# A change to a kernel

A Trainium2 kernel in Tile for eight cores. Each change is traced through the code before it is run; then its result is given, and at the end why.

## The inputs

From the reference program:

~~~python
D_MODEL = 1024
BATCH = 1
SEQ = 1024
DEPTH = 2
GRID_W = 64
CTX_LEN = 256
EPS = 1e-6
ROPE_BASE = 10000.0
Q_BLOCK = 128
MLA_HEADS = 8
MLA_NOPE = 64
MLA_ROPE = 32
MLA_V = 64
Q_LORA = 256
KV_LORA = 128
MLA_WIDTH = MLA_HEADS * MLA_V
LRU_HEADS = 4
LRU_WIDTH = 256
LRU_BLOCK = LRU_WIDTH // LRU_HEADS
CONV_W = 4
LRU_C = 8.0
SGU_GROUPS = 4
SGU_WIDTH = 256
SGU_GROUP_DIM = SGU_WIDTH // SGU_GROUPS
CHUNK = 128
MIX_WIDTH = MLA_WIDTH + LRU_WIDTH + SGU_WIDTH
IN_SIZES = (Q_LORA, KV_LORA, MLA_ROPE, LRU_WIDTH, LRU_WIDTH, SGU_WIDTH, SGU_WIDTH)
IN_WIDTH = sum(IN_SIZES)
IN_SPLITS = tuple(int(s) for s in np.cumsum(IN_SIZES)[:-1])
D_FF_RAW = -(-8 * D_MODEL // 3)
D_FF = (D_FF_RAW + 255) // 256 * 256
kernel_name = 'hybrid_mla_rglru_sgu_dit_block'
F32 = jnp.float32
~~~

The reference program's inputs, by name, type and shape, before any split over the cores:

~~~text
x: bfloat16 [1, 1024, 1024]
c: bfloat16 [1, 1024]
ctx: bfloat16 [1, 256, 1024]
c_ctx: bfloat16 [1024]
norm1: bfloat16 [2, 1024]
norm2: bfloat16 [2, 1024]
w_ada: bfloat16 [2, 1024, 6144]
b_ada: bfloat16 [2, 6144]
w_in: bfloat16 [2, 1024, 1440]
q_a_norm: bfloat16 [2, 256]
w_q_b: bfloat16 [2, 256, 768]
kv_a_norm: bfloat16 [2, 128]
w_kv_b: bfloat16 [2, 128, 1024]
conv_w: bfloat16 [2, 4, 256]
conv_b: bfloat16 [2, 256]
lru_w_r: bfloat16 [2, 2, 4, 64, 64]
lru_b_r: bfloat16 [2, 2, 256]
lru_w_i: bfloat16 [2, 2, 4, 64, 64]
lru_b_i: bfloat16 [2, 2, 256]
lru_lam: bfloat16 [2, 2, 256]
sgu_norm: bfloat16 [2, 256]
sgu_w: bfloat16 [2, 4, 128, 128]
sgu_b: bfloat16 [2, 4, 128]
out_norm: bfloat16 [2, 1024]
w_out: bfloat16 [2, 1024, 1024]
w_ffn_in: bfloat16 [2, 1024, 5632]
w_ffn_out: bfloat16 [2, 2816, 1024]
final_norm: bfloat16 [1024]
~~~

## The kernel

This version passes the check below. Parts that the changes do not touch are left out, as marked.

~~~python
import numpy as np
import concourse.bass as bass
from concourse import mybir
F32 = mybir.dt.float32
BF = mybir.dt.bfloat16
HF = mybir.dt.float16
AF = mybir.ActivationFunctionType
OP = mybir.AluOpType
AX = mybir.AxisListType
CORES = ("core_a", "core_b", "hbm")
EPS = 1e-6
NC_ = 32
NX = 128
T = NC_ + NX
CONVW = 163
def input_shard_spec():
    return {
        "x": (None, CORES, None),
        "w_ada": (None, None, CORES),
        "b_ada": (None, CORES),
    }
def _rope_tables():
    half = 16
    t = np.arange(1024)
    row = (t // 64).astype(np.float32)
    col = (t % 64).astype(np.float32)
    freq = (10000.0 ** (-np.arange(0, half, 2, dtype=np.float32) / half)).astype(np.float32)
    ar = row[:, None] * freq
    ac = col[:, None] * freq
    ang = np.concatenate([ar, ar, ac, ac], axis=-1).astype(np.float32)
    return np.ascontiguousarray(np.stack([np.cos(ang).T, np.sin(ang).T], axis=1)).astype(np.float32)
def kernel(tc, ins, outs):
# ... lines 33 to 35 left out
    pid = nc.partition_id()
    rope_d = nc.inline_tensor(_rope_tables(), name="rope_tab")
    id_d = nc.inline_tensor(np.eye(128, dtype=np.float32), name="ident_tab")
# ... lines 39 to 42 left out
    const = pool("const")
    wts = pool("wts")
    chunks = pool("chunks", 14)
    act = pool("act")
    rot = pool("rot", 2)
    rot3 = pool("rot3", 3)
    ps = es.enter_context(tc.psum_pool(name="ps", bufs=4))
    ps2 = es.enter_context(tc.psum_pool(name="ps2", bufs=2))
    ident_f = const.tile([128, 128], F32, name="ident_f")
    nc.scalar.dma_start(out=ident_f[:], in_=id_d[:, :])
    vec0 = const.tile([28, 128], BF, name="vec0")
    nc.scalar.dma_start(out=vec0[0:8, :], in_=ins["c"][:, :].rearrange("o (n p) -> (o n) p", p=128))
    nc.scalar.dma_start(out=vec0[8:16, :], in_=ins["c_ctx"][:].rearrange("(n p) -> n p", p=128))
    bada = const.tile([1, 2, 768], BF, name="bada")
    xin = act.tile([128, 1024], BF, name="xin", tag="att")
    nc.sync.dma_start(out=xin[:], in_=ins["x"][0, :, :])
    cin = act.tile([32, 1024], BF, name="cin", tag="attc")
    nc.sync.dma_start(out=cin[:], in_=ins["ctx"][0, bass.ds(pid * 32, 32), :])
    nc.scalar.dma_start(out=bada[:], in_=ins["b_ada"][:, :].rearrange("(o l) f -> o l f", o=1))
    wada = []
    for l in range(2):
        wa = []
        for q in range(3):
            ch = chunks.tile([128, 8, 256], BF, name="fin_t", tag="fin")
            nc.sync.dma_start(out=ch[:], in_=ins["w_ada"][l, :, 256 * q:256 * (q + 1)].rearrange("(k p) f -> p k f", p=128))
            wa.append(ch)
        wada.append(wa)
        if l == 0:
            cch = act.tile([128, 1024], BF, name="cch", tag="asq")
            nc.sync.dma_start(out=cch[:], in_=ins["ctx"][0, bass.ds((pid // 4) * 128, 128), :])
    vecs = const.tile([110, 128], BF, name="vecs")
    col = {}
    r = 0
    for name, n in (("norm1", 8), ("norm2", 8), ("out_norm", 8), ("q_a_norm", 2), ("kv_a_norm", 1),
                    ("conv_w", 8), ("conv_b", 2), ("lru_b_r", 4), ("lru_b_i", 4), ("lru_lam", 4), ("sgu_norm", 2)):
        ap = ins[name]
        if len(ap.shape) == 3:
            src = ap[:, :, :].rearrange("l a (n p) -> (l a n) p", p=128)
        else:
            src = ap[:, :].rearrange("l (n p) -> (l n) p", p=128)
        nc.scalar.dma_start(out=vecs[r:r + 2 * n, :], in_=src)
        for l in range(2):
            col[name, l] = r + l * n
        r += 2 * n
    nc.scalar.dma_start(out=vecs[r:r + 8, :], in_=ins["final_norm"][:].rearrange("(n p) -> n p", p=128))
    col["final_norm", 0] = r
    ropet = const.tile([96, 2, T], F32, name="ropet")
    nc.scalar.dma_start(out=ropet[64:96, :, NC_:], in_=rope_d[:, :, bass.ds(pid * 128, 128)])
    nc.vector.memset(ropet[64:96, 0:1, 0:NC_], 1.0)
    nc.vector.memset(ropet[64:96, 1:2, 0:NC_], 0.0)
    def load_weights(l):
        w = {}
        w["in"] = {}
        for c0, c1 in ((256, 416), (416, 672), (0, 256), (672, 928), (928, 1184), (1184, 1440)):
            ch = chunks.tile([128, 8, c1 - c0], BF, name="win_t", tag="fin")
            nc.sync.dma_start(out=ch[:], in_=ins["w_in"][l, :, c0:c1].rearrange("(k p) f -> p k f", p=128))
            for c in range(c0, c1, 32):
                w["in"][c] = (ch, c - c0)
        w["q"] = wts.tile([128, 2, 768], BF, name="w_q_t", tag="w_q")
        nc.sync.dma_start(out=w["q"][:], in_=ins["w_q_b"][l, :, :].rearrange("(k p) f -> p k f", p=128))
        w["kv"] = wts.tile([128, 1024], BF, name="w_kv_t", tag="w_kv")
        nc.sync.dma_start(out=w["kv"][:], in_=ins["w_kv_b"][l, :, :])
        w["sg"] = wts.tile([128, 4, 128], BF, name="w_sg_t", tag="w_sg")
        nc.sync.dma_start(out=w["sg"][:], in_=ins["sgu_w"][l, :, :, :].rearrange("g p q -> p g q"))
        bd = wts.tile([128, 2, 2, 2, 128], BF, name="bd_t", tag="bd")
        nc.gpsimd.memset(bd[:], 0.0)
        for gi, nm in enumerate(("lru_w_r", "lru_w_i")):
            for hf in range(2):
                for d in range(2):
                    nc.sync.dma_start(
                        out=bd[64 * hf:64 * hf + 64, gi, d, :, 64 * hf:64 * hf + 64],
                        in_=ins[nm][l, d, :, :, :].rearrange("(t f) i j -> f i t j", f=2)[hf],
                    )
        w["bd"] = bd
        bsb = wts.tile([128, 2, 128], BF, name="bsb_t", tag="bsb")
        for g in range(4):
            nc.sync.dma_start(
                out=bsb[64 * (g % 2):64 * (g % 2) + 64, g // 2, :],
                in_=ins["sgu_b"][l, g:g + 1, :].to_broadcast([64, 128]),
            )
        w["bsb"] = bsb
        w["out"] = []
        for j in (3, 2, 0, 1):
            ch = chunks.tile([128, 2, 1024], BF, name="wo_t", tag="fin")
            nc.sync.dma_start(out=ch[:], in_=ins["w_out"][l, 256 * j:256 * (j + 1), :].rearrange("(k p) f -> p k f", p=128))
            w["out"].append((j, ch))
        w["out"] = dict(w["out"])
        w["fin"] = []
        for j in range(11):
            pair = []
            for hlf in range(2):
                ch = chunks.tile([128, 8, 256], BF, name="fin_t", tag="fin")
                nc.sync.dma_start(
                    out=ch[:],
                    in_=ins["w_ffn_in"][l, :, 2816 * hlf + 256 * j:2816 * hlf + 256 * (j + 1)].rearrange("(k p) f -> p k f", p=128),
                )
                pair.append(ch)
            w["fin"].append(pair)
        w["fout"] = []
        for j in range(11):
            fo = chunks.tile([128, 2, 1024], BF, name="fout_t", tag="fin")
            nc.sync.dma_start(out=fo[:], in_=ins["w_ffn_out"][l, 256 * j:256 * (j + 1), :].rearrange("(k p) f -> p k f", p=128))
            w["fout"].append(fo)
        return w
    ident_b = const.tile([128, 128], BF, name="ident_b")
    nc.vector.tensor_copy(ident_b[:], ident_f[:])
    ident_h = const.tile([128, 128], HF, name="ident_h")
    nc.vector.tensor_copy(ident_h[:], ident_f[:])
    epst = const.tile([128, 1], F32, name="epst")
    nc.vector.memset(epst[:], EPS)
    set_a = lambda: nc.scalar.preload_act_table_set("natural_log_exp_and_others")
    two = const.tile([128, 1], F32, name="two")
    nc.vector.memset(two[:], 2.0)
    mhalf = const.tile([128, 4], F32, name="mhalf")
    nc.vector.memset(mhalf[:], -0.5)
    ones = {}
    for dim in (1024, 512, 256, 128):
        o = const.tile([128, 128], BF, name=f"ones{dim}")
        nc.gpsimd.memset(o[:], 1.0 / dim)
        ones[dim] = o
    cps = ps.tile([128, 16], BF, name="cps", tag="mm")
    nc.tensor.transpose(cps[:], vec0[0:16, :], ident_b[0:16, 0:16])
    csil = const.tile([128, 8, 2], HF, name="csil")
    nc.scalar.activation(csil[:].rearrange("p k w -> p w k"), cps[:].rearrange("p (w k) -> p w k", w=2), AF.Silu)
    one2 = const.tile([1, 2], HF, name="one2")
    nc.vector.memset(one2[:], 1.0)
    colv = const.tile([128, 110], F32, name="colv")
    vps = ps.tile([128, 110], BF, name="vps", tag="mm")
    nc.tensor.transpose(vps[:], vecs[:], ident_b[0:110, 0:110])
    nc.vector.tensor_copy(colv[:], vps[:])
    def C(name, l, i=0):
        k = col[name, l] + i
        return colv[:, k:k + 1]
    mods = []
    def modulation(l):
        mine = act.tile([2, 768], HF, name="ada_mine", tag="ptc")
        every = act.tile([2, 8, 768], HF, name="ada_every", tag="ga")
        for f in range(3):
            aps = ps.tile([2, 256], F32, name="aps", tag="mm")
            for k in range(8):
                nc.tensor.matmul(aps[:], csil[:, k, :], wada[l][f][:, k, :], start=(k == 0), stop=False)
            nc.tensor.matmul(aps[:], one2[:], bada[:, l, 256 * f:256 * (f + 1)], start=False, stop=True)
            nc.vector.tensor_copy(mine[:, 256 * f:256 * (f + 1)], aps[:])
        with tc.collective(replica_groups=groups, shared_outs=[every[:]], sems=1) as cc:
            (recv,) = cc.sems
            inc = cc.remote_dma_broadcast_einops(every[:], mine[:], remote_sem=recv, repeat="R p f -> S p R f")
            cc.wait_inc(recv, inc, acquire=[every[:]])
        mps = ps.tile([128, 48, 2], HF, name="mps", tag="mm")
        ev = every[:].rearrange("p r (a b) -> p (r a) b", b=128)
        for t in range(48):
            nc.tensor.transpose(mps[:, t, :], ev[:, t, :], ident_h[0:2, 0:2])
        mod = const.tile([128, 2, 6, 8], F32, name=f"mod{l}")
        nc.vector.tensor_copy(mod[:].rearrange("p w m t -> p (m t) w"), mps[:])
        ab = const.tile([128, 2, 2, 8], F32, name=f"ab{l}")
        for ni, (nm, kind) in enumerate((("norm1", 1), ("norm2", 4))):
            g = colv[:, col[nm, l]:col[nm, l] + 8]
            for w_ in range(2):
                nc.vector.scalar_tensor_tensor(ab[:, ni, w_, :], mod[:, w_, kind, :], 1.0, g, OP.add, OP.mult)
        return mod, ab
    lam = const.tile([128, 2, 4], F32, name="lam")
    for l in range(2):
        nc.vector.tensor_copy(lam[:, l, :], colv[:, col["lru_lam", l]:col["lru_lam", l] + 4])
    set_a()
    lama = const.tile([128, 2, 4], F32, name="lama")
    nc.scalar.activation(lama[:], lam[:], AF.Abs)
    lame = const.tile([128, 2, 4], F32, name="lame")
    nc.scalar.activation(lame[:], lama[:], AF.Exp, scale=-1.0)
    laml = const.tile([128, 2, 4], F32, name="laml")
    nc.scalar.activation(laml[:], lame[:], AF.Ln, bias=1.0)
    sp4 = const.tile([128, 2, 4], F32, name="sp4")
    nc.vector.tensor_scalar(sp4[:], lam[:], -1.0, 0.0, OP.mult, OP.max)
    nc.vector.tensor_tensor(sp4[:], sp4[:], laml[:], OP.add)
    nc.vector.tensor_scalar(sp4[:], sp4[:], 4.0, None, OP.mult)
    sp4n = const.tile([128, 2, 4], F32, name="sp4n")
    nc.vector.tensor_scalar(sp4n[:], sp4[:], -1.0, None, OP.mult)
    hb = const.tile([128, 2, 2, 4], F32, name="hb")
    for l in range(2):
        for gi, nm in enumerate(("lru_b_r", "lru_b_i")):
            nc.vector.tensor_scalar(hb[:, l, gi, :], colv[:, col[nm, l]:col[nm, l] + 4], 0.5, None, OP.mult)
    xT = const.tile([128, 8, T], F32, name="xT")
    xps = ps.tile([128, 8, 128], BF, name="xps", tag="mm")
    for k in range(8):
        nc.tensor.transpose(xps[:, k, :], xin[:, 128 * k:128 * (k + 1)], ident_b[:])
    nc.vector.tensor_copy(xT[:, :, NC_:], xps[:])
    xps2 = ps.tile([128, 8, 32], BF, name="xps2", tag="mm")
    for k in range(8):
        nc.tensor.transpose(xps2[:, k, :], cin[:, 128 * k:128 * (k + 1)], ident_b[0:32, 0:32])
    nc.vector.tensor_copy(xT[:, :, 0:NC_], xps2[:])
    def rstd_of(sq, ntile, dim, n, name):
        m = ps.tile([128, n], F32, name="ms_ps", tag="mm")
        for k in range(ntile):
            nc.tensor.matmul(m[:], ones[dim][:], sq[:, k, :], start=(k == 0), stop=(k == ntile - 1))
        rs = rot.tile([128, n], F32, name="rs_t", tag=f"rs{n}")
        nc.scalar.activation(rs[:], m[:], AF.Ln, bias=epst[:, 0:1])
        nc.scalar.activation(rs[:], rs[:], AF.Exp, scale=-0.5)
        return rs
    def norm_mod(src, n, ni, l, segs, dst, tg, xn=None):
        sq = act.tile([128, 8, n], BF, name="sq_t", tag="sqm")
        nc.scalar.activation(sq[:, 0:4, :], src[:, 0:4, :], AF.Square)
        nc.vector.tensor_tensor(sq[:, 4:8, :], src[:, 4:8, :], src[:, 4:8, :], OP.mult)
        rs = rstd_of(sq, 8, 1024, n, "n")
        if xn is None:
            xn = act.tile([128, 8, n], HF, name="xn_t", tag=f"xn{tg}")
        mod, ab = mods[l]
        for hlf in range(2):
            s = slice(4 * hlf, 4 * hlf + 4)
            nc.vector.tensor_tensor(xn[:, s, :], src[:, s, :], rs[:].unsqueeze(1).to_broadcast([128, 4, n]), OP.mult)
            for k in range(4 * hlf, 4 * hlf + 4):
                for c0, c1, w_ in segs:
                    a = ab[:, ni, w_, k:k + 1]
                    b = mod[:, w_, 3 * ni, k:k + 1]
                    if c1 - c0 >= 128:
                        nc.vector.tensor_scalar(dst[:, k, c0:c1], xn[:, k, c0:c1], a, b, OP.mult, OP.add)
                    else:
                        nc.scalar.activation(dst[:, k, c0:c1], xn[:, k, c0:c1], AF.Identity, bias=b, scale=a)
    KT = const.tile([97, 8, 1280], HF, name="KT", tag="KT")
    nc.gpsimd.memset(KT[96:97, :, :], 1.0)
    V = const.tile([128, 10, 8, 65], HF, name="V")
    nc.gpsimd.memset(V[:, :, :, 64:65], 1.0)
    halo = const.tile([128, 10, 12], HF, name="halo")
    nc.gpsimd.memset(halo[:], 0.0)
    SA = const.tile([128, 4, 17], F32, name="SA")
    nc.gpsimd.memset(SA[:], 0.0)
    SB = const.tile([128, 4, 17], F32, name="SB")
    nc.gpsimd.memset(SB[:], 0.0)
    SCALE = 1.0 / float(np.sqrt(96.0))
    def layer(l, w):
        last = l == 1
        mod, ab = mods[l]
        win = w["in"]
        Q0 = NC_ if last else 0
        NQ = T - Q0
        wkr = wts.tile([128, 8, 32], BF, name="wkr", tag="wkr")
        wch, wo_ = win[384]
        src = wch[:, :, wo_:wo_ + 32].rearrange("p k (b s e) -> p k b s e", b=2, s=2)
# ... lines 278 to 281 left out
        wqr = wts.tile([128, 2, 8, 32], BF, name="wqr", tag="wqr")
# ... lines 283 to 288 left out
        w["k"] = wts.tile([128, 512], BF, name="w_k_t", tag="w_k")
        nc.gpsimd.tensor_copy(w["k"][:].rearrange("p (h c) -> p h c", c=64), w["kv"][:].rearrange("p (h c) -> p h c", c=128)[:, :, 0:64])
        wsT = wts.tile([128, 4, 128], BF, name="wsT", tag="wsT")
        wps = ps.tile([128, 4, 128], BF, name="wps", tag="mm")
# ... lines 293 to 297 left out
        hT = act.tile([128, 8, T], HF, name="hT", tag="hT")
        norm_mod(xT, T, 0, l, ((NC_, T, 0), (0, NC_, 1)), hT, "m")
        def proj(c0, m, n0=0, tag="mm", pp=None, po=0):
            p = (pp or ps).tile([128, T - n0], F32, name="proj_ps", tag=tag)
            wt, off = win[c0]
            for k in range(8):
                nc.tensor.matmul(p[po:po + m, :], wt[:, k, off:off + m], hT[:, k, n0:], start=(k == 0), stop=(k == 7))
            return p
        snd = act.tile([128, T + 12], HF, name="snd", tag="snd")
        skr = act.tile([96, T], HF, name="skr", tag="skr")
        gath = act.tile([128, 8, T + 12], HF, name="gath", tag="gath")
        gkr = act.tile([96, 8, T], HF, name="gkr", tag="gkr")
        kvp = proj(256, 128)
        kva = act.tile([128, T], F32, name="kva", tag="kva")
        nc.vector.tensor_copy(kva[:], kvp[:])
        sqk = act.tile([128, 1, T], BF, name="sqk", tag="sqk")
        nc.scalar.activation(sqk[:, 0, :], kvp[:], AF.Square)
        krp = ps.tile([96, 2, T], F32, name="krp", tag="mm")
        for i_, wt in enumerate((wch[:, :, wo_:wo_ + 32], wkr[:])):
            for k in range(8):
                nc.tensor.matmul(krp[64:96, i_, :], wt[:, k, :], hT[:, k, :], start=(k == 0), stop=(k == 7))
        kt1 = act.tile([96, 2, T], F32, name="kt1", tag="kt1")
        nc.vector.tensor_tensor(kt1[64:96, :, :], krp[64:96, :, :], ropet[64:96, :, :], OP.mult)
        nc.vector.tensor_tensor(skr[64:96, :], kt1[64:96, 0, :], kt1[64:96, 1, :], OP.add)
        rsk = rstd_of(sqk, 1, 128, T, "k")
        nc.vector.scalar_tensor_tensor(snd[:, 0:T], kva[:], C("kv_a_norm", l), rsk[:], OP.mult, OP.mult)
        xe = act.tile([128, 2, 166], F32, name="xe", tag="xe")
# ... lines 325 to 332 left out
        with tc.collective(replica_groups=groups, shared_outs=[gath[:], gkr[:]], sems=1) as cc:
            (recv,) = cc.sems
            inc = cc.remote_dma_broadcast_einops(gkr[64:96, :, :], skr[64:96, :], remote_sem=recv, repeat="R p f -> S p R f")
            inc += cc.remote_dma_broadcast_einops(gath[:], snd[:], remote_sem=recv, repeat="R p f -> S p R f")
            cc.wait_inc(recv, inc, acquire=[gath[:], gkr[:]])
        qa = act.tile([128, 2, T], F32, name="qa", tag="qa")
        sqq = act.tile([128, 2, T], BF, name="sqq", tag="sqq")
# ... lines 340 to 344 left out
        qan = act.tile([128, 2, T], HF, name="qan", tag="qan")
        for t in range(2):
            nc.vector.scalar_tensor_tensor(qan[:, t, :], qa[:, t, :], C("q_a_norm", l, t), rsq[:], OP.mult, OP.mult)
        qT = act.tile([97, 8, T], HF, name="qT", tag="qT")
        for h0, nh in ((0, 3), (3, 3), (6, 2)):
            qp = ps.tile([96, nh, T], F32, name="qps", tag="mm")
            rp = ps.tile([96, nh, T], F32, name="rps", tag="mm")
# ... lines 352 to 360 left out
            t1 = rot.tile([96, 3, T], F32, name="qt1", tag="qt1", bufs=1)
            t2 = rot.tile([96, 3, T], F32, name="qt2", tag="qt2", bufs=1)
            cosb = ropet[64:96, 0:1, :].to_broadcast([32, nh, T])
            sinb = ropet[64:96, 1:2, :].to_broadcast([32, nh, T])
            nc.vector.tensor_tensor(t1[64:96, 0:nh, :], qp[64:96, :, :], cosb, OP.mult)
            nc.vector.tensor_tensor(t2[64:96, 0:nh, :], rp[64:96, :, :], sinb, OP.mult)
            nc.vector.tensor_tensor(qT[64:96, h0:h0 + nh, :], t1[64:96, 0:nh, :], t2[64:96, 0:nh, :], OP.add)
        if not last:
            cc3 = act.tile([128, 3, 8, 128], HF, name="cc3", tag="ga")
            ccT = cc3[:, 0, :, :]
            cps_ = ps.tile([128, 8, 128], BF, name="cc_ps", tag="mm")
            for k in range(8):
                nc.tensor.transpose(cps_[:, k, :], cch[:, 128 * k:128 * (k + 1)], ident_b[:])
            nc.vector.tensor_copy(ccT, cps_[:])
            hcc = cc3[:, 1, :, :]
            norm_mod(ccT, 128, 0, l, ((0, 128, 1),), hcc, "c", cc3[:, 2, :, :])
        gr = act.tile([128, 2, NQ], F32, name="gr", tag="gr")
        su = act.tile([128, 2, NQ], F32, name="su", tag="su")
        def spatial_in(h_ap):
            p = ps.tile([128, 256], F32, name="sv_ps", tag="mm")
            for k in range(8):
                nc.tensor.matmul(p[:], h_ap(k), win[1184][0][:, k, :], start=(k == 0), stop=(k == 7))
            gv = rot.tile([128, 4, 64], F32, name="gv", tag="gv")
            nc.scalar.activation(gv[:].rearrange("p g c -> p (g c)"), p[:], AF.Gelu_apprx_tanh)
            gq = rot.tile([128, 4, 64], F32, name="gq", tag="gq")
            nc.vector.tensor_tensor(gq[:], gv[:], gv[:], OP.mult)
            gs = rot.tile([128, 4], F32, name="gs", tag="gs")
# ... lines 388 to 390 left out
            vg = rot.tile([128, 4, 64], HF, name="vg", tag="vg")
# ... lines 392 to 397 left out
        sp = act.tile([128, 2, NQ], F32, name="sp", tag="sp")
        parts = [(vgx, wsT[:], w["bsb"][:], NC_ - Q0, 128)]
        if not last:
            vgc = spatial_in(lambda k: hcc[:, k, :])
            wsc = act.tile([128, 4, 32], BF, name="wsc", tag="wsc")
            nc.vector.tensor_copy(wsc[:], wsT[:, :, bass.ds((pid % 4) * 32, 32)])
            bsc = act.tile([128, 2, 32], BF, name="bsc", tag="bsc")
            nc.vector.tensor_copy(bsc[:], w["bsb"][:, :, bass.ds((pid % 4) * 32, 32)])
            parts.append((vgc, wsc[:], bsc[:], 0, 32))
        for vg, ws, bs, c0, n in parts:
            for t in range(2):
                p = ps.tile([128, n], F32, name="sgu_ps", tag="mm")
# ... lines 410 to 412 left out
                tmp = rot.tile([128, 128], F32, name="sgt", tag="sgt")
                nc.vector.scalar_tensor_tensor(tmp[:, 0:n], p[:], C("sgu_norm", l, t), bs[:, t, :], OP.mult, OP.add)
                nc.vector.tensor_tensor(sp[:, t, c0:c0 + n], tmp[:, 0:n], su[:, t, c0:c0 + n], OP.mult)
        yT = act.tile([128, 8, NQ], HF, name="yT", tag="yT")
        def merge2(src, row, name):
            s2 = act.tile([128, 2, NQ], BF, name="m2sq", tag="m2sq" + name)
            nc.vector.tensor_tensor(s2[:], src[:], src[:], OP.mult)
            rs = rstd_of(s2, 2, 256, NQ, name)
            for t in range(2):
                nc.vector.scalar_tensor_tensor(yT[:, row + t, :], src[:, t, :], C("out_norm", l, row + t), rs[:], OP.mult, OP.mult)
# ... lines 423 to 429 left out
        xc = act.tile([128, 2, CONVW], HF, name="xc", tag="xc")
        for t in range(2):
            acc = rot.tile([128, CONVW], F32, name="cacc", tag="cacc")
            nc.vector.tensor_scalar(acc[:], xe[:, t, 0:CONVW], C("conv_w", l, t), C("conv_b", l, t), OP.mult, OP.add)
            for k in range(1, 4):
                o = xc[:, t, :] if k == 3 else acc[:]
                nc.vector.scalar_tensor_tensor(o, xe[:, t, k:k + CONVW], C("conv_w", l, 2 * k + t), acc[:], OP.mult, OP.add)
        tri = act.tile([128, 2, 4, CONVW], F32, name="tri", tag="tri")
        aT = act.tile([128, 4, CONVW], F32, name="aT", tag="aT")
        bT = act.tile([128, 4, CONVW], F32, name="bT", tag="bT")
        tnh = act.tile([128, 4, CONVW], F32, name="tnh", tag="tnh")
        for d in range(2):
            for t in range(2):
                p = ps.tile([128, 2, CONVW], F32, name="gate_ps", tag="mm")
# ... lines 444 to 453 left out
        l2 = act.tile([128, 4, CONVW], F32, name="l2", tag="hl")
# ... lines 455 to 467 left out
        SEG = ((0, NC_), (35, CONVW))
        summ = act.tile([128, 2, 2, 4], F32, name="summ", tag="summ")
        lsum = act.tile([128, 2, 4], F32, name="lsum", tag="lsum")
        for s, (c0, c1) in enumerate(SEG):
            nc.vector.tensor_reduce(lsum[:, s, :], tri[:, 0, :, c0:c1], AX.X, OP.add)
            nc.vector.scalar_tensor_tensor(lsum[:, s, :], lsum[:, s, :], float(c1 - c0), sp4n[:, l, :], OP.add, OP.mult)
        nc.scalar.activation(summ[:, 0, :, :], lsum[:], AF.Exp)
        def scan(dt, s, o, init):
            c0, c1 = SEG[s]
            a_, b_ = aT[:, dt, c0:c1], bT[:, dt, c0:c1]
            if dt >= 2:
                a_, b_, o = a_[:, ::-1], b_[:, ::-1], o[:, ::-1]
            nc.vector.tensor_tensor_scan(o, a_, b_, init, OP.mult, OP.add)
        hl = act.tile([128, 4, CONVW], F32, name="hl", tag="hl")
# ... lines 482 to 484 left out
        for s, (c0, c1) in enumerate(SEG):
            nc.vector.tensor_copy(summ[:, 1, s, 0:2], hl[:, 0:2, c1 - 1:c1].rearrange("p a b -> p (a b)"))
            nc.vector.tensor_copy(summ[:, 1, s, 2:4], hl[:, 2:4, c0:c0 + 1].rearrange("p a b -> p (a b)"))
        stp = ps.tile([16, 128], F32, name="stp", tag="mm")
        nc.tensor.transpose(stp[:], summ[:].rearrange("p a s d -> p (a s d)"), ident_f[:])
        ssnd = act.tile([16, 128], F32, name="ssnd", tag="ssnd")
        nc.vector.tensor_copy(ssnd[:], stp[:])
        sall = act.tile([16, 8, 128], F32, name="sall", tag="tri")
        with tc.collective(replica_groups=groups, shared_outs=[sall[:]], sems=1) as cc:
            (recv,) = cc.sems
            inc = cc.remote_dma_broadcast_einops(sall[:], ssnd[:], remote_sem=recv, repeat="R p f -> S p R f")
            cc.wait_inc(recv, inc, acquire=[sall[:]])
        gps = ps.tile([128, 8, 2, 2, 4], F32, name="gps", tag="mm")
        for r_ in range(8):
# ... lines 499 to 505 left out
        pre = act.tile([128, 4, 17], F32, name="pre", tag="pre")
        nc.vector.tensor_tensor_scan(pre[:].rearrange("p a b -> p (a b)"), SA[:].rearrange("p a b -> p (a b)"),
                                     SB[:].rearrange("p a b -> p (a b)"), 0.0, OP.mult, OP.add)
        car = act.tile([128, 4, 2], F32, name="car", tag="car")
# ... lines 510 to 512 left out
        hh = act.tile([128, 4, NQ], F32, name="hh", tag="tnh")
# ... lines 514 to 517 left out
        rec = act.tile([128, 2, NQ], F32, name="rec", tag="hl")
# ... lines 519 to 526 left out
        lctx = act.tile([128, 8, NC_], HF, name="lctx", tag="lctx")
        nc.gpsimd.tensor_copy(lctx[:], gath[:, :, 0:NC_])
        lcf = lctx[:].rearrange("p r c -> p (r c)")
        for i_ in range(4):
            for c0, n, src in ((0, 256, lcf), (256, 512, gath[:, 0:4, NC_:T]), (768, 512, gath[:, 4:8, NC_:T])):
                p = ps.tile([128, n], F32, name="kp", tag="mm")
# ... lines 533 to 535 left out
        for kt in range(10):
            src = lcf[:, 128 * kt:128 * kt + 128] if kt < 2 else gath[:, kt - 2, NC_:T]
            p = ps.tile([128, 512], F32, name="vp", tag="mm")
# ... lines 539 to 542 left out
        mxp = act.tile([128, 8, 3], F32, name="mxp", tag="mxp")
        mx = act.tile([128, 8], HF, name="mx", tag="mx")
        for h in range(8):
            for ci, (c0, n) in enumerate(((0, 512), (512, 512), (1024, 256))):
                p = ps.tile([128, n], F32, name="sc", tag="mm")
# ... lines 548 to 550 left out
        for hq in range(2):
            mrow = ps.tile([97, 4, 128], F32, name="mrow", tag="mm")
# ... lines 553 to 556 left out
        if not last:
            mxc = act.tile([128, 2], HF, name="mxc", tag="mxc")
            for i_ in range(2):
                p = ps.tile([128, 256], F32, name="scc", tag="mm")
# ... lines 561 to 563 left out
            mcr = ps.tile([97, 8, 32], F32, name="mcr", tag="mm")
# ... lines 565 to 568 left out
        att = act.tile([128, 8, 64], F32, name="att", tag="att")
        den = act.tile([128, 8], F32, name="den", tag="den")
        def finish(o, n, q, at_, dn_):
            nc.vector.reciprocal(dn_[0:n, 4 * q:4 * q + 4], o[0:n, :, 64:65].rearrange("p h o -> p (h o)"))
            nc.vector.tensor_tensor(at_[0:n, 4 * q:4 * q + 4, :], o[0:n, :, 0:64],
                                    dn_[0:n, 4 * q:4 * q + 4].unsqueeze(2).to_broadcast([n, 4, 64]), OP.mult)
        for hq in range(2):
            o = ps2.tile([128, 4, 65], F32, name="pv_ps", tag="pv")
            for hh_ in range(4):
                h = 4 * hq + hh_
                pt = rot.tile([128, 10, 128], BF, name="pt", tag="pt")
                for k0, kn in ((0, 4), (4, 4), (8, 2)):
                    p = ps2.tile([128, 4, 128], F32, name="st", tag="st")
# ... lines 582 to 589 left out
        if not last:
            attc = act.tile([32, 8, 64], F32, name="attc", tag="attc")
            denc = act.tile([32, 8], F32, name="denc", tag="denc")
            ptc = act.tile([128, 8, 2, 32], BF, name="ptc", tag="ptc")
            p = ps2.tile([128, 8, 2, 32], F32, name="stc", tag="st")
# ... lines 595 to 598 left out
            for hq in range(2):
                o = ps2.tile([32, 4, 65], F32, name="pvc", tag="pv")
# ... lines 601 to 606 left out
        for at_, n, c0 in todo:
            af = at_[:].rearrange("p h c -> p (h c)")
            sq = act.tile([128, 512], F32, name="asq", tag="asq")
            asum = rot.tile([128, 1], F32, name="asum", tag="asum")
# ... lines 611 to 613 left out
            an = rot.tile([128, 512], HF, name="an", tag="an")
            nc.vector.tensor_scalar(an[0:n, :], af, asum[0:n, :], None, OP.mult)
            tp = ps.tile([128, 4, n], HF, name="atp", tag="mm")
            for k in range(4):
                nc.tensor.transpose(tp[:, k, :], an[0:n, 128 * k:128 * k + 128], ident_h[0:n, 0:n])
            for k in range(4):
                nc.vector.tensor_scalar(yT[:, k, c0:c0 + n], tp[:, k, :], C("out_norm", l, k), None, OP.mult)
        segs = [(NC_, T, 0)] + ([] if last else [(0, NC_, 1)])
        korder = (6, 7, 4, 5, 0, 1, 2, 3)
        for m in range(8):
            p = ps.tile([128, NQ], F32, name="wo_ps", tag="mm")
            for i_, k in enumerate(korder):
                nc.tensor.matmul(p[:], w["out"][k // 2][:, k % 2, 128 * m:128 * m + 128], yT[:, k, :], start=(i_ == 0), stop=(i_ == 7))
            for c0, c1, w_ in segs:
                nc.vector.scalar_tensor_tensor(xT[:, m, c0:c1], p[:, c0 - Q0:c1 - Q0], mod[:, w_, 2, m:m + 1], xT[:, m, c0:c1], OP.mult, OP.add)
        h2 = act.tile([128, 8, NQ], HF, name="h2", tag="hT")
        norm_mod(xT[:, :, Q0:], NQ, 1, l, [(a - Q0, b - Q0, w_) for a, b, w_ in segs], h2, "m")
        ga = act.tile([128, 22, NQ], BF, name="ga", tag="ga")
        for j in range(22):
            p = ps.tile([128, 2, NQ], F32, name="ff_ps", tag="mm")
            for u in range(2):
                ch = w["fin"][j // 2][u]
                for k in range(8):
                    nc.tensor.matmul(p[:, u, :], ch[:, k, 128 * (j % 2):128 * (j % 2) + 128], h2[:, k, :], start=(k == 0), stop=(k == 7))
            sg = rot.tile([128, NQ], F32, name="sg", tag="sg")
            nc.scalar.activation(sg[:], p[:, 0, :], AF.Silu)
            nc.vector.tensor_tensor(ga[:, j, :], sg[:], p[:, 1, :], OP.mult)
        for m in range(8):
            p = ps.tile([128, NQ], F32, name="fo_ps", tag="mm")
            for j in range(22):
                nc.tensor.matmul(p[:], w["fout"][j // 2][:, j % 2, 128 * m:128 * m + 128], ga[:, j, :], start=(j == 0), stop=(j == 21))
            for c0, c1, w_ in segs:
                nc.vector.scalar_tensor_tensor(xT[:, m, c0:c1], p[:, c0 - Q0:c1 - Q0], mod[:, w_, 5, m:m + 1], xT[:, m, c0:c1], OP.mult, OP.add)
    mods.append(modulation(0))
    w0 = load_weights(0)
    mods.append(modulation(1))
    layer(0, w0)
    layer(1, load_weights(1))
    set_a()
    xf = xT[:, :, NC_:]
    sq = act.tile([128, 8, 128], BF, name="fsq", tag="sqm")
# ... lines 655 to 657 left out
    fin = act.tile([128, 8, 128], BF, name="fin_o", tag="xnm")
    for k in range(8):
        nc.vector.scalar_tensor_tensor(fin[:, k, :], xf[:, k, :], C("final_norm", 0, k), rs[:], OP.mult, OP.mult)
    fps = ps.tile([128, 8, 128], BF, name="fps", tag="mm")
    for k in range(8):
        nc.tensor.transpose(fps[:, k, :], fin[:, k, :], ident_b[:])
    omine = act.tile([128, 1024], BF, name="omine", tag="att")
    nc.vector.tensor_copy(omine[:], fps[:].rearrange("p k c -> p (k c)"))
    oall = const.tile([128, 8, 1024], BF, name="oall", tag="KT")
    with tc.collective(replica_groups=groups, shared_outs=[oall[:]], sems=1) as cc:
        (recv,) = cc.sems
        inc = cc.remote_dma_broadcast_einops(oall[:], omine[:], remote_sem=recv, repeat="R p f -> S p R f")
        cc.wait_inc(recv, inc, acquire=[oall[:]])
    nc.sync.dma_start(out=out[0, :, :].rearrange("(r p) f -> p r f", r=8), in_=oall[:])
    es.close()
~~~

## The check

Each version is built for the chip and then run in the instruction-level simulator with its race detector on. The run must end, and the outputs must be finite and agree with the reference within bounds. A version can fail by a data race, a semaphore race, a deadlock, NaN or inf, wrong values, a read of memory that it has not written, or a refusal by the build. The simulator fills memory that was never written with NaN and refuses most reads of bytes that still belong to an earlier tile. Tile gives a tile its slot at its first write; tiles of one tag take their slots in the order in which the code first writes them, while other ready work may be reordered; a deadlock over slots is found when the kernel is built.

## Change 1, to the kernel above

~~~diff
--- before.py
+++ after.py
@@ -1,6 +1,7 @@
 import numpy as np
 import concourse.bass as bass
 from concourse import mybir
+SYNC = mybir.DependencyInfo(mybir.DependencyClass.Sync, mybir.DependencyReason.DATA)
 F32 = mybir.dt.float32
 BF = mybir.dt.bfloat16
 HF = mybir.dt.float16
@@ -48,60 +49,73 @@
     rot3 = pool("rot3", 3)
     ps = es.enter_context(tc.psum_pool(name="ps", bufs=4))
     ps2 = es.enter_context(tc.psum_pool(name="ps2", bufs=2))
+    bulk_hist = []
+    def bulk(out, in_, after=None):
+        d = nc.sync.dma_start(out=out, in_=in_)
+        if len(bulk_hist) >= 3:
+            tc.add_manual_dep(d.ins, bulk_hist[-3].ins.name, SYNC, reason="few loads in flight")
+        if after is not None:
+            tc.add_manual_dep(d.ins, after.ins.name, SYNC, reason="message first")
+        bulk_hist.append(d)
+        return d
+    vec0 = const.tile([32, 128], BF, name="vec0")
+    nc.scalar.dma_start(out=vec0[0:8, :], in_=ins["c"][:, :].rearrange("o (n p) -> (o n) p", p=128))
+    nc.sync.dma_start(out=vec0[8:16, :], in_=ins["c_ctx"][:].rearrange("(n p) -> n p", p=128))
     ident_f = const.tile([128, 128], F32, name="ident_f")
-    nc.scalar.dma_start(out=ident_f[:], in_=id_d[:, :])
-    vec0 = const.tile([28, 128], BF, name="vec0")
-    nc.scalar.dma_start(out=vec0[0:8, :], in_=ins["c"][:, :].rearrange("o (n p) -> (o n) p", p=128))
-    nc.scalar.dma_start(out=vec0[8:16, :], in_=ins["c_ctx"][:].rearrange("(n p) -> n p", p=128))
-    bada = const.tile([1, 2, 768], BF, name="bada")
-    xin = act.tile([128, 1024], BF, name="xin", tag="att")
-    nc.sync.dma_start(out=xin[:], in_=ins["x"][0, :, :])
-    cin = act.tile([32, 1024], BF, name="cin", tag="attc")
-    nc.sync.dma_start(out=cin[:], in_=ins["ctx"][0, bass.ds(pid * 32, 32), :])
-    nc.scalar.dma_start(out=bada[:], in_=ins["b_ada"][:, :].rearrange("(o l) f -> o l f", o=1))
-    wada = []
-    for l in range(2):
+    nc.gpsimd.dma_start(out=ident_f[:], in_=id_d[:, :])
+    def load_ada(l):
         wa = []
         for q in range(3):
             ch = chunks.tile([128, 8, 256], BF, name="fin_t", tag="fin")
-            nc.sync.dma_start(out=ch[:], in_=ins["w_ada"][l, :, 256 * q:256 * (q + 1)].rearrange("(k p) f -> p k f", p=128))
+            bulk(ch[:], ins["w_ada"][l, :, 256 * q:256 * (q + 1)].rearrange("(k p) f -> p k f", p=128))
             wa.append(ch)
-        wada.append(wa)
-        if l == 0:
-            cch = act.tile([128, 1024], BF, name="cch", tag="asq")
-            nc.sync.dma_start(out=cch[:], in_=ins["ctx"][0, bass.ds((pid // 4) * 128, 128), :])
-    vecs = const.tile([110, 128], BF, name="vecs")
+        return wa
+    xin = act.tile([128, 1024], BF, name="xin", tag="att")
+    nc.scalar.dma_start(out=xin[:], in_=ins["x"][0, :, :])
+    wada = [load_ada(0)]
+    nc.scalar.dma_start(out=vec0[16:32, :], in_=ins["norm1"][:, :].rearrange("l (n p) -> (l n) p", p=128))
+    bada = const.tile([1, 2, 768], BF, name="bada")
+    nc.scalar.dma_start(out=bada[:], in_=ins["b_ada"][:, :].rearrange("(o l) f -> o l f", o=1))
+    cin = act.tile([32, 1024], BF, name="cin", tag="attc")
+    nc.sync.dma_start(out=cin[:], in_=ins["ctx"][0, bass.ds(pid * 32, 32), :])
+    cch = act.tile([128, 1024], BF, name="cch", tag="asq")
+    vecs = const.tile([94, 128], BF, name="vecs")
     col = {}
     r = 0
-    for name, n in (("norm1", 8), ("norm2", 8), ("out_norm", 8), ("q_a_norm", 2), ("kv_a_norm", 1),
-                    ("conv_w", 8), ("conv_b", 2), ("lru_b_r", 4), ("lru_b_i", 4), ("lru_lam", 4), ("sgu_norm", 2)):
+    for name, n in (("kv_a_norm", 1), ("q_a_norm", 2), ("conv_w", 8), ("conv_b", 2), ("lru_b_r", 4), ("lru_b_i", 4),
+                    ("lru_lam", 4), ("sgu_norm", 2), ("norm2", 8), ("out_norm", 8)):
         ap = ins[name]
         if len(ap.shape) == 3:
             src = ap[:, :, :].rearrange("l a (n p) -> (l a n) p", p=128)
         else:
             src = ap[:, :].rearrange("l (n p) -> (l n) p", p=128)
-        nc.scalar.dma_start(out=vecs[r:r + 2 * n, :], in_=src)
+        nc.gpsimd.dma_start(out=vecs[r:r + 2 * n, :], in_=src)
         for l in range(2):
             col[name, l] = r + l * n
         r += 2 * n
-    nc.scalar.dma_start(out=vecs[r:r + 8, :], in_=ins["final_norm"][:].rearrange("(n p) -> n p", p=128))
+    nc.gpsimd.dma_start(out=vecs[r:r + 8, :], in_=ins["final_norm"][:].rearrange("(n p) -> n p", p=128))
     col["final_norm", 0] = r
+    col["norm1", 0], col["norm1", 1] = 94 + 16, 94 + 24
     ropet = const.tile([96, 2, T], F32, name="ropet")
-    nc.scalar.dma_start(out=ropet[64:96, :, NC_:], in_=rope_d[:, :, bass.ds(pid * 128, 128)])
-    nc.vector.memset(ropet[64:96, 0:1, 0:NC_], 1.0)
-    nc.vector.memset(ropet[64:96, 1:2, 0:NC_], 0.0)
-    def load_weights(l):
+    nc.vector.memset(ropet[:], 0.0)
+    for p0 in (0, 64):
+        nc.gpsimd.dma_start(out=ropet[p0:p0 + 32, :, NC_:], in_=rope_d[:, :, bass.ds(pid * 128, 128)])
+        nc.vector.memset(ropet[p0:p0 + 32, 0:1, 0:NC_], 1.0)
+    def load_weights(l, after=None):
         w = {}
         w["in"] = {}
-        for c0, c1 in ((256, 416), (416, 672), (0, 256), (672, 928), (928, 1184), (1184, 1440)):
+        for n_, (c0, c1) in enumerate(((256, 416), (416, 672), (0, 256), (1184, 1440), (672, 928), (928, 1184))):
             ch = chunks.tile([128, 8, c1 - c0], BF, name="win_t", tag="fin")
-            nc.sync.dma_start(out=ch[:], in_=ins["w_in"][l, :, c0:c1].rearrange("(k p) f -> p k f", p=128))
+            bulk(ch[:], ins["w_in"][l, :, c0:c1].rearrange("(k p) f -> p k f", p=128), after if n_ >= 2 else None)
             for c in range(c0, c1, 32):
                 w["in"][c] = (ch, c - c0)
-        w["q"] = wts.tile([128, 2, 768], BF, name="w_q_t", tag="w_q")
-        nc.sync.dma_start(out=w["q"][:], in_=ins["w_q_b"][l, :, :].rearrange("(k p) f -> p k f", p=128))
-        w["kv"] = wts.tile([128, 1024], BF, name="w_kv_t", tag="w_kv")
-        nc.sync.dma_start(out=w["kv"][:], in_=ins["w_kv_b"][l, :, :])
+            if n_ == 2:
+                w["q"] = wts.tile([128, 2, 768], BF, name="w_q_t", tag="w_q")
+                bulk(w["q"][:], ins["w_q_b"][l, :, :].rearrange("(k p) f -> p k f", p=128))
+                w["kv"] = wts.tile([128, 1024], BF, name="w_kv_t", tag="w_kv")
+                bulk(w["kv"][:], ins["w_kv_b"][l, :, :])
+        if l == 0:
+            bulk(cch[:], ins["ctx"][0, bass.ds((pid // 4) * 128, 128), :])
         w["sg"] = wts.tile([128, 4, 128], BF, name="w_sg_t", tag="w_sg")
         nc.sync.dma_start(out=w["sg"][:], in_=ins["sgu_w"][l, :, :, :].rearrange("g p q -> p g q"))
         bd = wts.tile([128, 2, 2, 2, 128], BF, name="bd_t", tag="bd")
@@ -122,27 +136,28 @@
             )
         w["bsb"] = bsb
         w["out"] = []
-        for j in (3, 2, 0, 1):
-            ch = chunks.tile([128, 2, 1024], BF, name="wo_t", tag="fin")
-            nc.sync.dma_start(out=ch[:], in_=ins["w_out"][l, 256 * j:256 * (j + 1), :].rearrange("(k p) f -> p k f", p=128))
-            w["out"].append((j, ch))
-        w["out"] = dict(w["out"])
+        for j in range(4):
+            ch = chunks.tile([128, 8, 256], BF, name="wo_t", tag="fin")
+            bulk(ch[:], ins["w_out"][l, :, 256 * j:256 * (j + 1)].rearrange("(k p) f -> p k f", p=128))
+            w["out"].append(ch)
+        if l == 0:
+            wada.append(load_ada(1))
         w["fin"] = []
         for j in range(11):
             pair = []
             for hlf in range(2):
                 ch = chunks.tile([128, 8, 256], BF, name="fin_t", tag="fin")
-                nc.sync.dma_start(
-                    out=ch[:],
-                    in_=ins["w_ffn_in"][l, :, 2816 * hlf + 256 * j:2816 * hlf + 256 * (j + 1)].rearrange("(k p) f -> p k f", p=128),
-                )
+                bulk(ch[:], ins["w_ffn_in"][l, :, 2816 * hlf + 256 * j:2816 * hlf + 256 * (j + 1)].rearrange("(k p) f -> p k f", p=128))
                 pair.append(ch)
             w["fin"].append(pair)
         w["fout"] = []
-        for j in range(11):
-            fo = chunks.tile([128, 2, 1024], BF, name="fout_t", tag="fin")
-            nc.sync.dma_start(out=fo[:], in_=ins["w_ffn_out"][l, 256 * j:256 * (j + 1), :].rearrange("(k p) f -> p k f", p=128))
-            w["fout"].append(fo)
+        for j in range(4):
+            parts = []
+            for k0, k1 in ((0, 8), (8, 16), (16, 22)):
+                fo = chunks.tile([128, k1 - k0, 256], BF, name="fout_t", tag="fin")
+                bulk(fo[:], ins["w_ffn_out"][l, 128 * k0:128 * k1, 256 * j:256 * (j + 1)].rearrange("(k p) f -> p k f", p=128))
+                parts += [fo[:, k, :] for k in range(k1 - k0)]
+            w["fout"].append(parts)
         return w
     ident_b = const.tile([128, 128], BF, name="ident_b")
     nc.vector.tensor_copy(ident_b[:], ident_f[:])
@@ -160,65 +175,76 @@
         o = const.tile([128, 128], BF, name=f"ones{dim}")
         nc.gpsimd.memset(o[:], 1.0 / dim)
         ones[dim] = o
-    cps = ps.tile([128, 16], BF, name="cps", tag="mm")
-    nc.tensor.transpose(cps[:], vec0[0:16, :], ident_b[0:16, 0:16])
+    cps = ps.tile([128, 32], BF, name="cps", tag="mm")
+    nc.tensor.transpose(cps[:], vec0[:], ident_b[0:32, 0:32])
     csil = const.tile([128, 8, 2], HF, name="csil")
-    nc.scalar.activation(csil[:].rearrange("p k w -> p w k"), cps[:].rearrange("p (w k) -> p w k", w=2), AF.Silu)
+    nc.scalar.activation(csil[:].rearrange("p k w -> p w k"), cps[:, 0:16].rearrange("p (w k) -> p w k", w=2), AF.Silu)
     one2 = const.tile([1, 2], HF, name="one2")
     nc.vector.memset(one2[:], 1.0)
-    colv = const.tile([128, 110], F32, name="colv")
-    vps = ps.tile([128, 110], BF, name="vps", tag="mm")
-    nc.tensor.transpose(vps[:], vecs[:], ident_b[0:110, 0:110])
-    nc.vector.tensor_copy(colv[:], vps[:])
+    colv = const.tile([128, 126], F32, name="colv")
+    nc.vector.tensor_copy(colv[:, 94:126], cps[:])
     def C(name, l, i=0):
         k = col[name, l] + i
         return colv[:, k:k + 1]
     mods = []
     def modulation(l):
-        mine = act.tile([2, 768], HF, name="ada_mine", tag="ptc")
-        every = act.tile([2, 8, 768], HF, name="ada_every", tag="ga")
+        mine = act.tile([2, 768], HF, name="ada_mine", tag="ada_mine")
         for f in range(3):
             aps = ps.tile([2, 256], F32, name="aps", tag="mm")
             for k in range(8):
                 nc.tensor.matmul(aps[:], csil[:, k, :], wada[l][f][:, k, :], start=(k == 0), stop=False)
             nc.tensor.matmul(aps[:], one2[:], bada[:, l, 256 * f:256 * (f + 1)], start=False, stop=True)
             nc.vector.tensor_copy(mine[:, 256 * f:256 * (f + 1)], aps[:])
+        mps = ps.tile([128, 6, 2], HF, name="mps", tag="mm")
+        for t in range(6):
+            nc.tensor.transpose(mps[:, t, :], mine[:, 128 * t:128 * (t + 1)], ident_h[0:2, 0:2])
+        msnd = act.tile([128, 6, 2], HF, name="msnd", tag="msnd")
+        nc.vector.tensor_copy(msnd[:], mps[:])
+        every = act.tile([128, 8, 6, 2], HF, name="ada_every", tag="ada_every")
         with tc.collective(replica_groups=groups, shared_outs=[every[:]], sems=1) as cc:
             (recv,) = cc.sems
-            inc = cc.remote_dma_broadcast_einops(every[:], mine[:], remote_sem=recv, repeat="R p f -> S p R f")
+            inc = cc.remote_dma_broadcast_einops(every[:].rearrange("p r a b -> p r (a b)"), msnd[:].rearrange("p a b -> p (a b)"),
+                                                 remote_sem=recv, repeat="R p f -> S p R f")
+            trig = cc.last_trigger
             cc.wait_inc(recv, inc, acquire=[every[:]])
-        mps = ps.tile([128, 48, 2], HF, name="mps", tag="mm")
-        ev = every[:].rearrange("p r (a b) -> p (r a) b", b=128)
-        for t in range(48):
-            nc.tensor.transpose(mps[:, t, :], ev[:, t, :], ident_h[0:2, 0:2])
+        return every, trig
+    def modulation_end(l, every):
         mod = const.tile([128, 2, 6, 8], F32, name=f"mod{l}")
-        nc.vector.tensor_copy(mod[:].rearrange("p w m t -> p (m t) w"), mps[:])
+        nc.vector.tensor_copy(mod[:].rearrange("p w m t -> p (m t) w"), every[:].rearrange("p r a w -> p (r a) w"))
         ab = const.tile([128, 2, 2, 8], F32, name=f"ab{l}")
-        for ni, (nm, kind) in enumerate((("norm1", 1), ("norm2", 4))):
-            g = colv[:, col[nm, l]:col[nm, l] + 8]
-            for w_ in range(2):
-                nc.vector.scalar_tensor_tensor(ab[:, ni, w_, :], mod[:, w_, kind, :], 1.0, g, OP.add, OP.mult)
-        return mod, ab
+        mods.append((mod, ab))
+        gain(l, 0)
+    def gain(l, ni):
+        mod, ab = mods[l]
+        nm, kind = (("norm1", 1), ("norm2", 4))[ni]
+        g = colv[:, col[nm, l]:col[nm, l] + 8]
+        for w_ in range(2):
+            nc.vector.scalar_tensor_tensor(ab[:, ni, w_, :], mod[:, w_, kind, :], 1.0, g, OP.add, OP.mult)
     lam = const.tile([128, 2, 4], F32, name="lam")
-    for l in range(2):
-        nc.vector.tensor_copy(lam[:, l, :], colv[:, col["lru_lam", l]:col["lru_lam", l] + 4])
-    set_a()
     lama = const.tile([128, 2, 4], F32, name="lama")
-    nc.scalar.activation(lama[:], lam[:], AF.Abs)
     lame = const.tile([128, 2, 4], F32, name="lame")
-    nc.scalar.activation(lame[:], lama[:], AF.Exp, scale=-1.0)
     laml = const.tile([128, 2, 4], F32, name="laml")
-    nc.scalar.activation(laml[:], lame[:], AF.Ln, bias=1.0)
     sp4 = const.tile([128, 2, 4], F32, name="sp4")
-    nc.vector.tensor_scalar(sp4[:], lam[:], -1.0, 0.0, OP.mult, OP.max)
-    nc.vector.tensor_tensor(sp4[:], sp4[:], laml[:], OP.add)
-    nc.vector.tensor_scalar(sp4[:], sp4[:], 4.0, None, OP.mult)
     sp4n = const.tile([128, 2, 4], F32, name="sp4n")
-    nc.vector.tensor_scalar(sp4n[:], sp4[:], -1.0, None, OP.mult)
     hb = const.tile([128, 2, 2, 4], F32, name="hb")
-    for l in range(2):
-        for gi, nm in enumerate(("lru_b_r", "lru_b_i")):
-            nc.vector.tensor_scalar(hb[:, l, gi, :], colv[:, col[nm, l]:col[nm, l] + 4], 0.5, None, OP.mult)
+    def late_vectors():
+        vps = ps.tile([128, 94], BF, name="vps", tag="mm")
+        nc.tensor.transpose(vps[:], vecs[:], ident_b[0:94, 0:94])
+        nc.vector.tensor_copy(colv[:, 0:94], vps[:])
+        gain(0, 1)
+    def lru_constants():
+        for l in range(2):
+            nc.vector.tensor_copy(lam[:, l, :], colv[:, col["lru_lam", l]:col["lru_lam", l] + 4])
+        nc.scalar.activation(lama[:], lam[:], AF.Abs)
+        nc.scalar.activation(lame[:], lama[:], AF.Exp, scale=-1.0)
+        nc.scalar.activation(laml[:], lame[:], AF.Ln, bias=1.0)
+        nc.vector.tensor_scalar(sp4[:], lam[:], -1.0, 0.0, OP.mult, OP.max)
+        nc.vector.tensor_tensor(sp4[:], sp4[:], laml[:], OP.add)
+        nc.vector.tensor_scalar(sp4[:], sp4[:], 4.0, None, OP.mult)
+        nc.vector.tensor_scalar(sp4n[:], sp4[:], -1.0, None, OP.mult)
+        for l in range(2):
+            for gi, nm in enumerate(("lru_b_r", "lru_b_i")):
+                nc.vector.tensor_scalar(hb[:, l, gi, :], colv[:, col[nm, l]:col[nm, l] + 4], 0.5, None, OP.mult)
     xT = const.tile([128, 8, T], F32, name="xT")
     xps = ps.tile([128, 8, 128], BF, name="xps", tag="mm")
     for k in range(8):
@@ -256,7 +282,7 @@
                     else:
                         nc.scalar.activation(dst[:, k, c0:c1], xn[:, k, c0:c1], AF.Identity, bias=b, scale=a)
     KT = const.tile([97, 8, 1280], HF, name="KT", tag="KT")
-    nc.gpsimd.memset(KT[96:97, :, :], 1.0)
+    nc.vector.memset(KT[96:97, :, :], 1.0)
     V = const.tile([128, 10, 8, 65], HF, name="V")
     nc.gpsimd.memset(V[:, :, :, 64:65], 1.0)
     halo = const.tile([128, 10, 12], HF, name="halo")
@@ -365,6 +391,9 @@
             nc.vector.tensor_tensor(t1[64:96, 0:nh, :], qp[64:96, :, :], cosb, OP.mult)
             nc.vector.tensor_tensor(t2[64:96, 0:nh, :], rp[64:96, :, :], sinb, OP.mult)
             nc.vector.tensor_tensor(qT[64:96, h0:h0 + nh, :], t1[64:96, 0:nh, :], t2[64:96, 0:nh, :], OP.add)
+        if l == 0:
+            late_vectors()
+            lru_constants()
         if not last:
             cc3 = act.tile([128, 3, 8, 128], HF, name="cc3", tag="ga")
             ccT = cc3[:, 0, :, :]
@@ -623,9 +652,11 @@
         for m in range(8):
             p = ps.tile([128, NQ], F32, name="wo_ps", tag="mm")
             for i_, k in enumerate(korder):
-                nc.tensor.matmul(p[:], w["out"][k // 2][:, k % 2, 128 * m:128 * m + 128], yT[:, k, :], start=(i_ == 0), stop=(i_ == 7))
+                nc.tensor.matmul(p[:], w["out"][m // 2][:, k, 128 * (m % 2):128 * (m % 2) + 128], yT[:, k, :], start=(i_ == 0), stop=(i_ == 7))
             for c0, c1, w_ in segs:
                 nc.vector.scalar_tensor_tensor(xT[:, m, c0:c1], p[:, c0 - Q0:c1 - Q0], mod[:, w_, 2, m:m + 1], xT[:, m, c0:c1], OP.mult, OP.add)
+        if l == 0:
+            every1, _ = modulation(1)
         h2 = act.tile([128, 8, NQ], HF, name="h2", tag="hT")
         norm_mod(xT[:, :, Q0:], NQ, 1, l, [(a - Q0, b - Q0, w_) for a, b, w_ in segs], h2, "m")
         ga = act.tile([128, 22, NQ], BF, name="ga", tag="ga")
@@ -638,15 +669,18 @@
             sg = rot.tile([128, NQ], F32, name="sg", tag="sg")
             nc.scalar.activation(sg[:], p[:, 0, :], AF.Silu)
             nc.vector.tensor_tensor(ga[:, j, :], sg[:], p[:, 1, :], OP.mult)
+        if l == 0:
+            modulation_end(1, every1)
+            gain(1, 1)
         for m in range(8):
             p = ps.tile([128, NQ], F32, name="fo_ps", tag="mm")
             for j in range(22):
-                nc.tensor.matmul(p[:], w["fout"][j // 2][:, j % 2, 128 * m:128 * m + 128], ga[:, j, :], start=(j == 0), stop=(j == 21))
+                nc.tensor.matmul(p[:], w["fout"][m // 2][j][:, 128 * (m % 2):128 * (m % 2) + 128], ga[:, j, :], start=(j == 0), stop=(j == 21))
             for c0, c1, w_ in segs:
                 nc.vector.scalar_tensor_tensor(xT[:, m, c0:c1], p[:, c0 - Q0:c1 - Q0], mod[:, w_, 5, m:m + 1], xT[:, m, c0:c1], OP.mult, OP.add)
-    mods.append(modulation(0))
-    w0 = load_weights(0)
-    mods.append(modulation(1))
+    every0, trig0 = modulation(0)
+    w0 = load_weights(0, trig0)
+    modulation_end(0, every0)
     layer(0, w0)
     layer(1, load_weights(1))
     set_a()
~~~

### Trace

1. The hunks, in order.
   - `SYNC` constant.
   - `bulk` wraps sync loads with manual dependencies; `vec0` becomes [32,128] with norm1 in rows 16 to 31; the loads move between queues; `load_ada`.
   - `vecs` shrinks to 94 rows, the `col` numbering changes, and `ropet` gets a full memset and two loads.
   - `load_weights`: new order, `after`, `cch` load moved, `wo_t` and `fout_t` cut by output column, ada chunks of layer 1 in the middle (tag `fin`, 14 slots).
   - `cps` [128,32]; `colv` [128,126], written at 94:126; `modulation` transposes before sending; `modulation_end`, `gain`, `late_vectors`, `lru_constants`.
   - `KT` memset moves to Vector.
   - `late_vectors()` and `lru_constants()` called in `layer`, after the q loop.
   - `w["out"][m // 2][:, k, ...]`; `modulation(1)`, `modulation_end(1, ...)`, `w["fout"][m // 2][j]`; new top-level order.

2. `bulk` asks: can the manual dependencies form a cycle? Load i waits on load i-3, always earlier in program order, and `after` is the trigger of modulation 0, traced before `load_weights(0, trig0)`. The trigger needs `msnd`, which needs the three ada chunks, `vec0`, `bada`, `one2` and the identity. None of these waits on the trigger. No cycle comes from these edges.

3. `fin` slots, 14 in all. First writes are ada0 1 to 3, win 4 to 9, wo 10 to 13, ada1 14 to 16, fin 17 to 38, fout 39 to 50. Chunk 15 takes the slot of chunk 1, which modulation 0 releases. Chunk 17 takes that of chunk 3, also released there. Chunk 18 waits for a win chunk, whose last reads are in layer 0's projections and need no later chunk. `modulation(1)` needs chunks 14 to 16, all loadable before any fin chunk. Chunk 39 needs slots from fin 25, read in the j loop. Layer 1's loads queue after these and are released in reading order. The largest shapes are [128,8,256] and [128,2,1024], both 4096 bytes per partition, so the slot size does not change.

4. Weight indices. For m = 0, `w["out"][0][:, k, 0:128]` holds rows 128k, columns 0 to 127; m = 7 reads chunk 3, offset 128, columns 896 to 1023. `fout` for m = 7, j = 21: parts has 8 + 8 + 6 = 22 entries, entry 21 is k = 5 of the third chunk, row block 21. Both agree with the product wanted, and `korder` only permutes k.

5. The message. `mps` [128,6,2] in fp16 takes six transposes of [2,128]; each output is two 2-byte elements at an offset of 4t bytes, so every pair is one aligned word, the case in which the Trainium skill's PSUM page puts each element at its own address. `every` [128,8,6,2] read as `p (r a) w` gives column 6r + a, the same 48 blocks as before: 768 × 8 = 6144 = 48 × 128. `mod` then has the same contents.

6. `ropet`: the memset precedes the loads on the same tile, so Tile orders them; rows 64:96 get cos 1 and sin 0 for the context columns. The read remains at 64:96. Values unchanged.

7. `vec0` and norm1: rows 16 to 23 are layer 0, 24 to 31 layer 1. `colv[:, 94:126]` receives all 32 columns, so norm1 lies at 94 + 16 = 110 and 94 + 24 = 118. `gain(0, 0)` reads 110:118, written before. That one is supplied.

8. The other columns of `colv`. Widths per two layers: kv_a_norm 2, q_a_norm 4, conv_w 16, conv_b 4, lru_b_r 8, lru_b_i 8, lru_lam 8, sgu_norm 4, norm2 16, out_norm 16, giving 86, plus final_norm 8 = 94. The size fits. So `col["kv_a_norm", 0]` is 0 and `col["q_a_norm", 0]` is 2. Who writes columns 0:94, and when? The removed lines `nc.tensor.transpose(vps[:], vecs[:], ident_b[0:110, 0:110])` and `nc.vector.tensor_copy(colv[:], vps[:])` used to do so before any layer. Now the only writer is `nc.vector.tensor_copy(colv[:, 0:94], vps[:])` inside `late_vectors`.

9. Where is `late_vectors` called? The name is new, so no unchanged left-out line can call it. Its single call is `if l == 0: late_vectors()` after the loop `for h0, nh in ((0, 3), (3, 3), (6, 2))`. Walking layer 0 up to there:
   - `norm_mod(xT, T, 0, l, ...)` reads `ab` and `mod`, both written by `modulation_end(0, every0)`.
   - `nc.vector.scalar_tensor_tensor(snd[:, 0:T], kva[:], C("kv_a_norm", l), rsk[:], OP.mult, OP.mult)` reads `colv[:, 0:1]`. Nothing has written it.
   - `qan` reads `C("q_a_norm", l, t)`, columns 2 and 3. Also unwritten.
   - then `late_vectors()`.

10. Might Tile move the copy ahead of those reads? Tile takes dependencies from the traced order, and here the read is traced first, so the later copy is a write after a read and must follow it. No ordering brings the data earlier. Might an earlier tile have left values? `colv` is a `const` tile written for the first time only at 94:126, and columns 0:94 hold no data of this tile. With never-written memory filled with NaN, the read at `snd` meets unwritten bytes. It would next spread into `snd` and through the broadcast into `gath` on every core.

11. Remaining places. `lru_constants` precedes the gates that use `hb` and `sp4n` in the printed order; `gain(0, 1)` precedes the second `norm_mod`. Removed `set_a()` before the lambda activations removes only a table preload. The `KT` memset starts at partition 96 of an SBUF tile, on Vector, which the Trainium skill allows as an SBUF writer. `ga` was shared with `ada_every`; now `every` has its own tag, so `every1` survives the j loop. New tags add 1536 + 32 + 192 bytes per partition; the total cannot be formed from the printed lines.

12. Weighing. The slot order, indices and message layout close. The reads of `colv` columns 0, 2 and 3 before their only writer are certain on every schedule and on every core. The first met is the `kv_a_norm` scalar in layer 0. It is a read of memory never written; NaN in `snd` would be its consequence, should the read itself go unreported. The forecast is a failure by an unwritten read.

Verdict before the run: it reads memory that it has not written, or goes out of bounds (chance of passing: 3 in 100).

### Result

The version read memory that it had not written, or went out of bounds.

~~~text
concourse.bass_interp.WorkerFailure: Worker process crashed during simulation: 1 (exit code 1), 2 (exit code 1), 3 (exit code 1), 4 (exit code 1), 5 (exit code 1), 6 (exit code 1), 7 (exit code 1), 8 (exit code 1)
Worker 1 raised RuntimeError: Attempt to read data for sbuf tensor colv_188 (id: 28) accessed memory that's uninitialized
(The other workers' errors are in this exception's `raised`, and on stderr.)
~~~

## Trying a fix

Steps 8 to 10 found it: `colv_188` is `colv`, the first unwritten column read being 0, at `snd` in layer 0. Columns 0 to 93 must be written before `snd`; calling `late_vectors()` there also serves `qan`, after `mods[0]` exists, and keeps the vectors late.

~~~diff
--- before.py
+++ after.py
@@ -346,4 +346,6 @@
         nc.vector.tensor_tensor(kt1[64:96, :, :], krp[64:96, :, :], ropet[64:96, :, :], OP.mult)
         nc.vector.tensor_tensor(skr[64:96, :], kt1[64:96, 0, :], kt1[64:96, 1, :], OP.add)
+        if l == 0:
+            late_vectors()
         rsk = rstd_of(sqk, 1, 128, T, "k")
         nc.vector.scalar_tensor_tensor(snd[:, 0:T], kva[:], C("kv_a_norm", l), rsk[:], OP.mult, OP.mult)
@@ -393,5 +395,4 @@
             nc.vector.tensor_tensor(qT[64:96, h0:h0 + nh, :], t1[64:96, 0:nh, :], t2[64:96, 0:nh, :], OP.add)
         if l == 0:
-            late_vectors()
             lru_constants()
         if not last:
~~~

The copy into `colv[:, 0:94]` is now traced before `snd` and `qan`, and all 94 rows of `vecs` are loaded. `gain(0, 1)` still follows `modulation_end(0, every0)`. The tile `vps` takes one `mm` bank, freed by its copy, so no slot cycle appears. The left-out lines and everything after the first crash, above all `modulation(1)` in mid-layer and its collective, have not yet been run through; that is the remaining risk. Chance of passing: 86 in 100.

The patched version passed the check.

The passing run confirms that the moved call cures the fault, and that the rest of the change holds under the check together with it; no hunk was tested alone, and the patched version was not run on a chip. "Columns 0 to 93 must be written before `snd`" is too wide: `snd` reads only column 0 in layer 0. The patch gives up some of the lateness: `vps` and `gain(0, 1)` are now traced ahead of `snd`, though still inside layer 0.

## Why change 1 failed

The deciding rule comes from the check and the code: bytes must be written before they are read, and Tile keeps a write behind a read that is traced earlier. Before the change, `nc.vector.tensor_copy(colv[:], vps[:])` protected these reads by filling all 110 columns before any layer was traced.

A chip would be harmed too (not run): by the code's order, `snd` and `qan` would be scaled by whatever SBUF held there, and `snd` is broadcast to every core.

The trace in hindsight. The forecast before the first run was right, by the right cause; steps 8 to 10 decided it. The pass of the patched version settles that slots, indices, message layout and space hold under the check. No second fault appeared.

To carry over. When a change splits one early fill of a constant table into an early and a late part, list every read of the late columns and check that it is traced after the late write.
